# A change to a kernel

A Trainium2 kernel in Tile for eight cores. Each change is traced through the code before it is run; then its result is given, and at the end why.

## The inputs

From the reference program:

~~~python
D_MODEL = 2048
BATCH = 1
SEQ = 512
DEPTH = 1
HEAD_DIM = 64
N_HEADS_A = 16
N_HEADS_B = 16
N_KV_B = 2
REP_B = N_HEADS_B // N_KV_B
D_A = N_HEADS_A * HEAD_DIM
D_B = N_HEADS_B * HEAD_DIM
D_KV_B = N_KV_B * HEAD_DIM
D_MIX = D_A + D_B
IN_COLS = 3 * D_A + D_B + 2 * D_KV_B
N_ALIBI = N_HEADS_A + N_HEADS_B
DILATED_CFG = ((128, 1), (512, 4), (2048, 16))
SWA_WINDOW = 128
BLK = 128
D_FF = -(-(8 * D_MODEL) // (3 * 256)) * 256
EPS = 1e-6
kernel_name = "hybrid_dilated_swa_sink_alibi"
_drawn_inputs = setup_float32
def setup_float32(seed: int = 0) -> dict:
    key = jax.random.key(0)
    ks = jax.random.split(key, 12)
    f32 = jnp.float32
    x = jax.random.normal(ks[0], (BATCH, SEQ, D_MODEL), f32)
    attn_norm = 1.0 + 0.05 * jax.random.normal(ks[1], (DEPTH, D_MODEL), f32)
    w_in = jax.random.normal(ks[2], (DEPTH, D_MODEL, IN_COLS), f32) * D_MODEL ** -0.5
    sinks = 0.5 * jax.random.normal(ks[3], (DEPTH, N_HEADS_B), f32)
    out_norm_a = 1.0 + 0.05 * jax.random.normal(ks[4], (DEPTH, D_A), f32)
    out_norm_b = 1.0 + 0.05 * jax.random.normal(ks[5], (DEPTH, D_B), f32)
    w_out = jax.random.normal(ks[6], (DEPTH, D_MIX, D_MODEL), f32) * D_MIX ** -0.5
    ffn_norm = 1.0 + 0.05 * jax.random.normal(ks[7], (DEPTH, D_MODEL), f32)
    w_gate = jax.random.normal(ks[8], (DEPTH, D_MODEL, D_FF), f32) * D_MODEL ** -0.5
    w_up = jax.random.normal(ks[9], (DEPTH, D_MODEL, D_FF), f32) * D_MODEL ** -0.5
    w_down = jax.random.normal(ks[10], (DEPTH, D_FF, D_MODEL), f32) * D_FF ** -0.5
    final_norm = 1.0 + 0.05 * jax.random.normal(ks[11], (D_MODEL,), f32)
    return {"x": x, "attn_norm": attn_norm, "w_in": w_in, "sinks": sinks,
            "out_norm_a": out_norm_a, "out_norm_b": out_norm_b, "w_out": w_out,
            "ffn_norm": ffn_norm, "w_gate": w_gate, "w_up": w_up, "w_down": w_down,
            "final_norm": final_norm}
def setup_float32(seed=0):
    import zlib
    import numpy as np
    out = dict(_drawn_inputs(seed))
    spreads = {}
    factors = {}
    for name, (base, spread) in spreads.items():
        noise = np.random.default_rng([zlib.crc32(name.encode()), seed]).standard_normal(out[name].shape)
        drawn = base * np.exp(spread * noise) if base else spread * noise
        out[name] = __import__('jax').numpy.asarray(drawn.astype(out[name].dtype))
    for name, factor in factors.items():
        out[name] = (out[name] * factor).astype(out[name].dtype)
    return out
def setup_inputs():
    return {k: jnp.asarray(v).astype(jnp.bfloat16) for k, v in setup_float32(0).items()}
~~~

## The kernel

This version passes the check below.

~~~python
import contextlib
import numpy as np
from concourse import mybir
import concourse.bass as bass
from concourse.masks import make_identity
ALL = ("core_a", "core_b", "hbm")
BF = mybir.dt.bfloat16
F32 = mybir.dt.float32
ACT = mybir.ActivationFunctionType
ALU = mybir.AluOpType
AX = mybir.AxisListType
ET = mybir.EngineType
EPS = 1e-6
NEG = -1e30
D = 2048
def input_shard_spec():
    return {
        "sinks": (None, ALL),
        "out_norm_a": (None, ALL),
        "out_norm_b": (None, ALL),
        "w_out": (None, None, ALL),
        "ffn_norm": (None, ALL),
        "w_gate": (None, None, ALL),
        "w_up": (None, None, ALL),
        "w_down": (None, None, ALL),
        "final_norm": (ALL,),
    }
def tables():
    p = np.arange(128)[:, None]
    j = np.arange(512)[None, :]
    dist = 384 + p - j
    mult = ((dist <= 128).astype(np.float64) + (dist % 4 == 0) + (dist % 16 == 0)) * (dist >= 0)
    lnm = np.where(mult > 0, np.log(np.maximum(mult, 1e-9)), NEG).astype(np.float32)
    idx = np.arange(32, dtype=np.float64)
    s = np.exp2(-8.0 * (idx + 1.0) / 32)
    sa, sb = s[0::2], s[1::2]
    sl = np.stack([[-sa[2 * c], -sa[2 * c + 1], -sb[2 * c], -sb[2 * c + 1]] for c in range(8)])
    return lnm, np.broadcast_to(sl[:, None, :], (8, 128, 4)).astype(np.float32).copy()
def weave(dense, light):
    n, m = len(dense), len(light)
    i = 0
    for j, f in enumerate(light):
        f()
        upto = (j + 1) * n // m
        while i < upto:
            dense[i]()
            i += 1
    while i < n:
        dense[i]()
        i += 1
def kernel(tc, ins, outs):
    nc = tc.nc
    G = [list(range(8))]
    x = ins["x"][0]
    w_in = ins["w_in"][0]
    out = outs[0][0]
    lnm_np, sl_np = tables()
    lnm_d = nc.inline_tensor(lnm_np, name="lnm")
    sl_d = nc.inline_tensor(sl_np, name="slopes")
    def after(later, earlier):
        tc.add_manual_dep(later.ins, earlier.ins.name,
                          mybir.DependencyInfo(mybir.DependencyClass.Sync, mybir.DependencyReason.DATA), reason="order")
    with contextlib.ExitStack() as st:
        st.enter_context(tc.manual_schedule(engines={ET.PE, ET.DVE, ET.Activation, ET.Pool, ET.SP}))
        pool = st.enter_context(tc.sbuf_pool(name="sb", bufs=1))
        rot = st.enter_context(tc.sbuf_pool(name="rot", bufs=3))
        attn_cm = tc.sbuf_pool(name="attn", bufs=1, side="right")
        attn = attn_cm.__enter__()
        psum = st.enter_context(tc.psum_pool(name="ps", bufs=1))
        upl = st.enter_context(tc.sbuf_pool(name="upl", bufs=2))
        early_cm = tc.sbuf_pool(name="early", bufs=1)
        early = early_cm.__enter__()
        nbufs = {"mm": 3, "S": 2, "PT": 2, "po": 1}
        def bank(tag, shape, dt=F32):
            return psum.tile(shape, dt, tag=tag, name=tag, bufs=nbufs[tag])
        GX = pool.tile([128, 4, 8, 260], BF, name="GX")
        G2 = pool.tile([128, 4, 8, 258], BF, name="G2")
        AC = pool.tile([128, 2, 5, 8, 256], BF, name="AC")
        AR = pool.tile([128, 2, 4, 256], BF, name="AR")
        wd = pool.tile([128, 6, 8, 256], BF, name="wd")
        wdf = wd[:].rearrange("p j r f -> p (j r f)")
        acf = AC[:].rearrange("p h j r f -> p (h j r f)")
        xT = wdf[:, 0:8192].rearrange("p (k s) -> p k s", k=16)
        xs = [wdf[:, 8192:10240], wdf[:, 10240:12288], acf[:, 0:2048], acf[:, 2048:4096]]
        wkv = acf[:, 4096:8192].rearrange("p (k c) -> p k c", k=16)
        g2f = G2[:].rearrange("p t r f -> p (t r f)")
        X2 = GX[:].rearrange("p i r f -> p (i r f)")[:, 0:8256].rearrange("p (t r f) -> p t r f", t=4, r=8)
        cc = st.enter_context(
            tc.collective(replica_groups=G, shared_outs=[t[:] for t in (GX, G2, AC, AR)], sems=24)
        )
        sems = list(cc.sems)
        def bcast(dst, src, pattern, sizes=None):
            sem = sems.pop(0)
            inc = cc.remote_dma_broadcast_einops(dst.bitcast(F32), src.bitcast(F32), remote_sem=sem, repeat=pattern,
                                                 sizes=sizes)
            trig = cc.last_trigger
            cc.wait_inc(sem, inc, acquire=[dst])
            return trig
        xv = x.rearrange("(t p) d -> p t d", p=128)
        wA = [g2f[:, 4128 + 2048 * i:4128 + 2048 * i + 2048].rearrange("p (k c) -> p k c", k=16) for i in range(2)]
        wA.append(acf[:, 16896:18944].rearrange("p (k c) -> p k c", k=16))
        wA.append(acf[:, 10240:12288].rearrange("p (k c) -> p k c", k=16))
        wv = w_in.rearrange("(k p) c -> p k c", p=128)
        gains = early.tile([16, 128], BF, name="gains")
        gain2 = early.tile([4, 128], BF, name="gain2")
        aux = AR[:].rearrange("p h b f -> p (h b f)").bitcast(F32)
        lnm, dist = aux[:, 0:512], aux[:, 512:1024]
        slc = pool.tile([128, 4], F32, name="slc")
        snk = pool.tile([128, 2], BF, name="snk")
        def ld_x(t):
            nc.sync.dma_start(out=xs[t], in_=xv[:, t, :])
        def ld_wa(kc):
            for i in range(3):
                nc.sync.dma_start(out=wA[i][:, 4 * kc:4 * kc + 4, :],
                                  in_=wv[:, 4 * kc:4 * kc + 4, bass.ds(pid * 128 + 1024 * i, 128)])
        nc.scalar.dma_start(out=gains[0:16, :], in_=ins["attn_norm"][0].rearrange("(k p) -> k p", p=128))
        nc.scalar.dma_start(out=gain2[0:1, :], in_=ins["out_norm_a"][:, :])
        nc.scalar.dma_start(out=gain2[1:2, :], in_=ins["out_norm_b"][:, :])
        nc.scalar.dma_start(out=gain2[2:4, :], in_=ins["ffn_norm"][0].rearrange("(k p) -> k p", p=128))
        ld_x(0)
        ld_x(1)
        pid = nc.sync.partition_id()
        ld_wa(0)
        ld_wa(1)
        ld_wa(2)
        nc.sync.dma_start(out=lnm, in_=lnm_d[:, :])
        nc.sync.dma_start(out=slc[:], in_=sl_d[bass.ds(pid, 1), :, :].rearrange("o p f -> (o p) f"))
        nc.sync.dma_start(out=snk[:], in_=ins["sinks"][:, :].to_broadcast([128, 2]))
        ld_wa(3)
        for kc in range(2):
            nc.sync.dma_start(out=wkv[:, 8 * kc:8 * kc + 8, :], in_=wv[:, 8 * kc:8 * kc + 8, 4096:4352])
        for kc in range(2):
            nc.sync.dma_start(out=wA[3][:, 8 * kc:8 * kc + 8, :],
                              in_=wv[:, 8 * kc:8 * kc + 8, bass.ds(pid * 128 + 3072, 128)])
        ld_x(2)
        ld_x(3)
        wo = pool.tile([128, 16, 256], BF, name="wo")
        xo = pool.tile([128, 4, 256], BF, name="xo")
        gf = pool.tile([128, 256], BF, name="gf")
        def ld_wo(gate):
            for q in range(2):
                d = nc.sync.dma_start(out=wo[:, 8 * q:8 * q + 8, :],
                                      in_=ins["w_out"][0].rearrange("(k p) c -> p k c", p=128)[:, 8 * q:8 * q + 8, :])
                after(d, gate)
            nc.sync.dma_start(out=xo[:], in_=xv[:, :, bass.ds(pid * 256, 256)])
            nc.sync.dma_start(out=gf[:], in_=ins["final_norm"][:].rearrange("(o c) -> o c", o=1).to_broadcast([128, 256]))
        wgu = {}
        def load_up_block(b, p, gate, names=("w_gate", "w_up")):
            lo, hi = 256 * b, min(704, 256 * b + 256)
            for n in names:
                w = p.tile([128, 16, hi - lo], BF, name=f"{n}{b}", bufs=1)
                wgu[n, b] = w
                for q in range(2):
                    d = nc.sync.dma_start(out=w[:, 8 * q:8 * q + 8, :],
                                          in_=ins[n][0].rearrange("(k p) c -> p k c", p=128)[:, 8 * q:8 * q + 8, lo:hi])
                    if gate is not None:
                        after(d, gate)
        warm = pool.tile([128, 512], BF, name="warm")
        nc.vector.memset(warm[:], 0.5)
        idb = pool.tile([128, 128], BF, name="idb")
        make_identity(nc, idb[:])
        idf = pool.tile([128, 128], F32, name="idf")
        make_identity(nc, idf[:])
        onf = pool.tile([128, 128], F32, name="onf")
        nc.vector.memset(onf[:], 1.0)
        onb = pool.tile([128, 1], BF, name="onb")
        nc.vector.memset(onb[:], 1.0)
        mhalf = pool.tile([128, 4], F32, name="mhalf")
        nc.vector.memset(mhalf[:], -0.5)
        gc = pool.tile([128, 4], F32, name="gc")
        gcb = pool.tile([128, 16], BF, name="gcb")
        mhs = pool.tile([128, 1], F32, name="mhs")
        def rstd_from(dst, src, n):
            w = int(np.prod(dst.shape[1:]))
            nc.gpsimd.tensor_scalar(out=dst, in0=src, scalar1=1.0 / n, scalar2=EPS, op0=ALU.mult, op1=ALU.add)
            nc.gpsimd.tensor_tensor(out=dst, in0=dst, in1=mhalf[:, 0:w], op=ALU.pow)
        def bc_rows(dst, rstd, n):
            ps = bank("S", [128, 128 * n])
            for t in range(n):
                dg = rot.tile([128, 128], F32, name="dg")
                nc.vector.tensor_scalar(out=dg[:], in0=idf[:], scalar1=rstd[:, t:t + 1], scalar2=None, op0=ALU.mult)
                nc.tensor.matmul(ps[:, t * 128:(t + 1) * 128], onf[:], dg[:], start=True, stop=True)
            nc.scalar.copy(out=dst, in_=ps[:])
        nc.gpsimd.iota(dist, pattern=[[-1, 512]], base=384, channel_multiplier=1,
                       allow_small_or_imprecise_dtypes=True)
        mA = [attn.tile([128, 512], F32, name=f"mA{h}") for h in range(2)]
        mB = [attn.tile([128, 256], F32, name=f"mB{h}") for h in range(2)]
        nsk = pool.tile([128, 2], F32, name="nsk")
        LB0 = [attn.tile([128, 129], F32, name=f"LBz{h}") for h in range(2)]
        LB = [[attn.tile([128, 257], F32, name=f"LB{h}{i}") for i in range(2)] for h in range(2)]
        def biases():
            nc.vector.tensor_scalar(out=nsk[:], in0=snk[:], scalar1=-1.0, scalar2=None, op0=ALU.mult)
            for h in range(2):
                nc.vector.tensor_copy(out=LB0[h][:, 128:129], in_=nsk[:, h:h + 1])
                for i in range(2):
                    nc.vector.tensor_copy(out=LB[h][i][:, 256:257], in_=nsk[:, h:h + 1])
                nc.vector.scalar_tensor_tensor(out=mA[h][:], in0=dist, scalar=slc[:, h:h + 1], in1=lnm,
                                               op0=ALU.mult, op1=ALU.add)
                nc.gpsimd.tensor_scalar(out=mB[h][:], in0=dist[:, 256:512], scalar1=slc[:, 2 + h:3 + h], scalar2=None,
                                        op0=ALU.mult)
                nc.gpsimd.affine_select(out=mB[h][:], in_=mB[h][:], compare_op=ALU.is_ge, fill=NEG, base=128,
                                        pattern=[[-1, 256]], channel_multiplier=1)
                nc.gpsimd.affine_select(out=mB[h][:], in_=mB[h][:], compare_op=ALU.is_ge, fill=NEG, base=-1,
                                        pattern=[[1, 256]], channel_multiplier=-1)
        ssq = pool.tile([128, 4, 4], F32, name="ssq")
        rstd1 = pool.tile([128, 4], F32, name="rstd1")
        r1bc = attn.tile([128, 512], F32, name="r1bc")
        qT, kT, vA = [attn.tile([128, 512], BF, name=n) for n in ("qTa", "kTa", "vA")]
        qTb, kTb = [attn.tile([128, 512], BF, name=n) for n in ("qTb", "kTb")]
        vB = attn.tile([128, 256], BF, name="vB")
        acc = {}
        def x_tr(t, kh):
            def f():
                tp = bank("PT", [128, 8, 128], BF)
                for k in range(8):
                    nc.tensor.transpose(tp[:, k, :], xs[t][:, (8 * kh + k) * 128:(8 * kh + k + 1) * 128], idb[:])
                nc.vector.tensor_tensor(out=xT[:, 8 * kh:8 * kh + 8, t * 128:(t + 1) * 128], in0=tp[:],
                                        in1=gcb[:, 8 * kh:8 * kh + 8].unsqueeze(2).to_broadcast([128, 8, 128]),
                                        op=ALU.mult)
            return f
        def x_sq(t, q, n):
            w = D // n
            junk = acf[:, 14848:16896]
            nc.scalar.activation(out=junk[:, 0:w], in_=xs[t][:, q * w:(q + 1) * w], func=ACT.Square,
                                 accum_out=ssq[:, t, q:q + 1])
        def x_rstd(hf, n):
            ts = slice(2 * hf, 2 * hf + 2)
            if n == 1:
                rstd_from(rstd1[:, ts], ssq[:, ts, 0], D)
            else:
                nc.vector.reduce_sum(out=rstd1[:, ts], in_=ssq[:, ts, 0:n], axis=AX.X)
                rstd_from(rstd1[:, ts], rstd1[:, ts], D)
        def qkv_a(kc, hf):
            def f():
                if kc == 0:
                    acc["qk", hf] = bank("mm", [128, 2, 256])
                    acc["v", hf] = bank("mm", [128, 2, 128])
                qk, v = acc["qk", hf], acc["v", hf]
                for k in range(4 * kc, 4 * kc + 4):
                    r = xT[:, k, 256 * hf:256 * hf + 256]
                    nc.tensor.matmul(qk[:, 0, :], wA[0][:, k, :], r, start=k == 0, stop=k == 15, skip_group_check=True)
                    nc.tensor.matmul(qk[:, 1, :], wA[1][:, k, :], r, start=False, stop=k == 15, skip_group_check=True)
                    for t in range(2):
                        nc.tensor.matmul(v[:, t, :], xT[:, k, 256 * hf + t * 128:256 * hf + (t + 1) * 128],
                                         wA[2][:, k, :], start=(k == 0 and t == 0), stop=k == 15,
                                         skip_group_check=True)
                if kc == 3:
                    hs = slice(256 * hf, 256 * hf + 256)
                    nc.vector.scalar_tensor_tensor(out=qT[:, hs], in0=qk[:, 0, :], scalar=0.125, in1=r1bc[:, hs],
                                                   op0=ALU.mult, op1=ALU.mult)
                    nc.vector.tensor_tensor(out=kT[:, hs], in0=qk[:, 1, :], in1=r1bc[:, hs], op=ALU.mult)
                    for t in range(2):
                        nc.scalar.mul(vA[:, 256 * hf + t * 128:256 * hf + (t + 1) * 128], v[:, t, :],
                                      rstd1[:, 2 * hf + t:2 * hf + t + 1])
            return f
        wg = acf[:, 12288:14336].rearrange("p (k i c) -> p k i c", k=16, i=2)
        vTb = acf[:, 14336:14848]
        def kv_prep(kc):
            ks = slice(8 * kc, 8 * kc + 8)
            for i in range(2):
                nc.gpsimd.tensor_copy(out=wg[:, ks, i, :], in_=wkv[:, ks, bass.ds(grp * 64 + 128 * i, 64)])
        def kv(c, hf):
            def f():
                hs = slice(256 * hf, 256 * hf + 256)
                if c == 0:
                    acc["kv"] = bank("mm", [128, 256])
                p = acc["kv"]
                for k in range(8 * c, 8 * c + 8):
                    nc.tensor.matmul(p[:], wg[:, k, :, :].rearrange("p a b -> p (a b)"), xT[:, k, hs], start=k == 0,
                                     stop=k == 15)
                if c == 1:
                    nc.scalar.copy(out=vTb[64:128, hs], in_=p[64:128, :])
                    nc.vector.tensor_tensor(out=kTb[0:64, hs], in0=p[0:64, :], in1=r1bc[0:64, hs], op=ALU.mult)
                    nc.vector.tensor_copy(out=kTb[64:128, hs], in_=kTb[0:64, hs])
            return f
        def vb(hf):
            tp = bank("PT", [128, 2, 64], BF)
            for i in range(2):
                t = 2 * hf + i
                nc.tensor.transpose(tp[:, i, :], vTb[64:128, t * 128:(t + 1) * 128], idb[64:128, 64:128])
            for i in range(2):
                t = 2 * hf + i
                nc.scalar.mul(vB[:, t * 64:(t + 1) * 64], tp[:, i, :], rstd1[:, t:t + 1])
        def q_b(c, hf):
            def f():
                hs = slice(256 * hf, 256 * hf + 256)
                if c == 0:
                    acc["qb"] = bank("mm", [128, 256])
                for k in range(8 * c, 8 * c + 8):
                    nc.tensor.matmul(acc["qb"][:], wA[3][:, k, :], xT[:, k, hs], start=k == 0, stop=k == 15)
                if c == 1:
                    nc.vector.scalar_tensor_tensor(out=qTb[:, hs], in0=acc["qb"][:], scalar=0.125, in1=r1bc[:, hs],
                                                   op0=ALU.mult, op1=ALU.mult)
            return f
        trig = {}
        def attention(is_a, hf):
            q, k, v = (qT, kT, vA) if is_a else (qTb, kTb, vB)
            go, gcol = (0, 0) if is_a else (2, 1)
            st8 = {}
            def s1(t):
                def f():
                    k0 = 0 if is_a else max(0, t - 1)
                    nb = t + 1 - k0
                    nk = nb * 128
                    nm = rot.tile([128, 2], F32, name="nm", bufs=4)
                    ss = rot.tile([128, 2], F32, name="ss", bufs=4)
                    sps, Ls, Ps = [], [], []
                    for h in range(2):
                        hp = slice(64 * h, 64 * h + 64)
                        sp = bank("S", [128, 512])
                        nc.tensor.matmul(sp[:, 0:nk], q[hp, t * 128:(t + 1) * 128], k[hp, k0 * 128:k0 * 128 + nk],
                                         start=True, stop=True)
                        sps.append(sp)
                    for h in range(2):
                        if is_a:
                            L = attn.tile([128, 512], F32, name="L", bufs=3)
                            bias, init, ne = mA[h][:, 512 - nk:512], 3e38, nk
                        else:
                            L = LB0[h] if t == 0 else LB[h][t % 2]
                            bias, init, ne = mB[h][:, 256 - nk:256], nsk[:, h:h + 1], nk + 1
                        nc.vector.tensor_tensor_reduce(out=L[:, 0:nk], in0=sps[h][:, 0:nk], in1=bias, scale=-1.0,
                                                       scalar=init, op0=ALU.add, op1=ALU.min,
                                                       accum_out=nm[:, h:h + 1])
                        P = attn.tile([128, 513], BF, name="P", bufs=4)
                        nc.scalar.activation(out=P[:, 0:ne], in_=L[:, 0:ne], func=ACT.Exp, bias=nm[:, h:h + 1],
                                             scale=-1.0, accum_out=ss[:, h:h + 1])
                        Ps.append(P)
                    st8[t] = (k0, nb, nk, Ps, ss)
                return f
            def s1b(t):
                def f():
                    k0, nb, nk, Ps, ss = st8[t]
                    nc.vector.reciprocal(out=ss[:], in_=ss[:])
                    Pns = []
                    for h in range(2):
                        Pn = attn.tile([128, 512], BF, name="Pn", bufs=4)
                        nc.vector.tensor_scalar(out=Pn[:, 0:nk], in0=Ps[h][:, 0:nk], scalar1=ss[:, h:h + 1],
                                                scalar2=None, op0=ALU.mult)
                        Pns.append(Pn)
                    st8[t] = (k0, nb, nk, Pns)
                return f
            def s2(t):
                def f():
                    k0, nb, nk, Ps = st8[t]
                    pt = bank("PT", [128, 2, nk], BF)
                    for h in range(2):
                        for b in range(nb):
                            nc.tensor.transpose(pt[:, h, b * 128:(b + 1) * 128], Ps[h][:, b * 128:(b + 1) * 128], idb[:])
                    pts = attn.tile([128, 2, 512], BF, name="pts", bufs=2)
                    nc.vector.tensor_copy(out=pts[:, 0, 0:nk], in_=pt[:, 0, :])
                    nc.scalar.copy(out=pts[:, 1, 0:nk], in_=pt[:, 1, :])
                    st8[t] = (k0, nb, pts)
                return f
            def s3(t):
                def f():
                    k0, nb, pts = st8[t]
                    if t % 2 == 0:
                        st8["sq"] = attn.tile([128, 256], BF, name="sq", bufs=2)
                        st8["sd"] = attn.tile([128, 2, 130], BF, name="sd", bufs=4)
                    sq, sd = st8["sq"], st8["sd"]
                    po = bank("po", [128, 128])
                    for h in range(2):
                        hp = slice(64 * h, 64 * h + 64)
                        for b in range(nb):
                            kb = k0 + b
                            vv = (v[:, kb * 128 + 64 * h:kb * 128 + 64 * h + 64] if is_a
                                  else v[:, kb * 64:kb * 64 + 64])
                            nc.tensor.matmul(po[hp, :], vv, pts[:, h, b * 128:(b + 1) * 128], start=b == 0,
                                             stop=b == nb - 1)
                    i = t % 2
                    nc.scalar.activation(out=sq[:, 128 * i:128 * i + 128], in_=po[:], func=ACT.Square)
                    nc.vector.tensor_scalar(out=sd[:, i, 0:128], in0=po[:], scalar1=gc[:, gcol:gcol + 1], scalar2=None,
                                            op0=ALU.mult)
                return f
            def s4():
                sq, sd = st8["sq"], st8["sd"]
                pq = bank("po", [128, 2])
                for i in range(2):
                    nc.tensor.matmul(pq[:, i:i + 1], sq[:, 128 * i:128 * i + 128], onb[:], start=True, stop=True)
                nc.scalar.copy(out=sd[:, :, 128:130].bitcast(F32).rearrange("p t o -> p (t o)"), in_=pq[:])
                gw = GX[:, go + hf, :, :]
                trig[is_a, hf] = bcast(gw, sd[:].rearrange("p t f -> p (t f)"), "R p f -> S p R f")
            return {"s1": s1, "s1b": s1b, "s2": s2, "s3": s3, "s4": s4}
        x1 = pool.tile([128, 4, 256], F32, name="x1")
        rab = pool.tile([128, 2, 4], F32, name="rab")
        def w_out(hf):
            st8 = {}
            def part(t, i):
                def f():
                    if t % 2 == 0:
                        st8[i] = bank("mm", [128, 2, 256])
                    for r in range(8):
                        o = 130 * (t % 2)
                        nc.tensor.matmul(st8[i][:, t % 2, :], GX[:, 2 * i + hf, r, o:o + 128], wo[:, 8 * i + r, :], start=r == 0,
                                         stop=r == 7)
                return f
            def stats(i):
                def f():
                    for t in (2 * hf, 2 * hf + 1):
                        o = 130 * (t % 2) + 128
                        nc.vector.reduce_sum(out=rab[:, i, t:t + 1],
                                             in_=GX[:, 2 * i + hf, :, o:o + 2].bitcast(F32).rearrange("p r o -> p (r o)"), axis=AX.X)
                    ts = slice(2 * hf, 2 * hf + 2)
                    rstd_from(rab[:, i, ts], rab[:, i, ts], 1024)
                return f
            def fin_a(t):
                def f():
                    nc.vector.scalar_tensor_tensor(out=x1[:, t, :], in0=st8[0][:, t % 2, :], scalar=rab[:, 0, t:t + 1],
                                                   in1=xo[:, t, :], op0=ALU.mult, op1=ALU.add)
                return f
            def finx(t):
                def f():
                    x1b = rot.tile([128, 256], BF, name="x1b", bufs=2)
                    nc.vector.scalar_tensor_tensor(out=x1b[:], in0=st8[1][:, t % 2, :], scalar=rab[:, 1, t:t + 1],
                                                   in1=x1[:, t, :], op0=ALU.mult, op1=ALU.add)
                    st8["x", t] = x1b
                return f
            def fint(t):
                def f():
                    x1b = st8["x", t]
                    s2 = rot.tile([128, 258], BF, name="s2", bufs=4)
                    junk = rot.tile([128, 256], BF, name="junk", bufs=2)
                    nc.scalar.activation(out=junk[:, 0:256], in_=x1b[:], func=ACT.Square,
                                         accum_out=s2[:, 256:258].bitcast(F32))
                    tp = bank("PT", [128, 256], BF)
                    for c in range(2):
                        nc.tensor.transpose(tp[:, c * 128:(c + 1) * 128], x1b[:, c * 128:(c + 1) * 128], idb[:])
                    nc.vector.tensor_scalar(out=s2[:, 0:128], in0=tp[:, 0:128], scalar1=gc[:, 2:3],
                                            scalar2=None, op0=ALU.mult)
                    nc.vector.tensor_scalar(out=s2[:, 128:256], in0=tp[:, 128:256], scalar1=gc[:, 3:4],
                                            scalar2=None, op0=ALU.mult)
                    trig["x1", t] = bcast(G2[:, t, :, :], s2[:], "R p f -> S p R f")
                return f
            def finr(t):
                nc.vector.scalar_tensor_tensor(out=x1[:, t, :], in0=st8[1][:, t % 2, :], scalar=rab[:, 1, t:t + 1],
                                               in1=x1[:, t, :], op0=ALU.mult, op1=ALU.add)
            a, b = 2 * hf, 2 * hf + 1
            return {"A": [part(a, 0), part(b, 0)], "SA": stats(0), "FA": [fin_a(a), fin_a(b)], "SB": stats(1),
                    "B": [part(a, 1), part(b, 1)], "X": [finx(a), finx(b)], "T": [fint(a), fint(b)],
                    "R": lambda: (finr(a), finr(b))}
        rstd2 = pool.tile([128, 4], F32, name="rstd2")
        r2bc = pool.tile([128, 2, 256], F32, name="r2bc")
        def up_stats(hf):
            for t in (2 * hf, 2 * hf + 1):
                nc.vector.reduce_sum(out=rstd2[:, t:t + 1],
                                     in_=G2[:, t, :, 256:258].bitcast(F32).rearrange("p r o -> p (r o)"), axis=AX.X)
            ts = slice(2 * hf, 2 * hf + 2)
            rstd_from(rstd2[:, ts], rstd2[:, ts], D)
            bc_rows(r2bc[:, hf, :], rstd2[:, ts], 2)
        def up(j, hf):
            st8 = {}
            def rhs(k):
                return G2[:, 2 * hf:2 * hf + 2, k // 2, (k % 2) * 128:(k % 2) * 128 + 128]
            def mm(i, k0):
                def f():
                    if i == 0 and k0 == 0:
                        st8["p"] = bank("mm", [128, 2, 256] if j < 5 else [128, 1, 256])
                    w = wgu["wr"] if j == 5 else wgu[("w_gate", "w_up")[i], j // 2]
                    for k in range(k0, k0 + 8):
                        lw = w[:, k, :] if j == 5 else w[:, k, (j % 2) * 128:(j % 2) * 128 + 128]
                        nc.tensor.matmul(st8["p"][:, i, :].rearrange("p (t f) -> p t f", t=2), lw, rhs(k),
                                         start=k == 0, stop=k == 15)
                return f
            def fin():
                p = st8["p"]
                n = 128 if j < 5 else 64
                sl = upl.tile([128, 256], BF, name="sl")
                ac = upl.tile([128, 256], BF, name="ac", bufs=3)
                if j < 5:
                    gs = upl.tile([128, 2, 256], F32, name="gs")
                    nc.vector.tensor_tensor(out=gs[:], in0=p[:],
                                            in1=r2bc[:, hf:hf + 1, :].to_broadcast([128, 2, 256]), op=ALU.mult)
                    g, u = gs[:, 0, :], gs[:, 1, :]
                else:
                    gs = upl.tile([128, 2, 256], F32, name="gs")
                    nc.vector.tensor_tensor(out=gs[0:64, 0, :], in0=p[0:64, 0, :], in1=r2bc[0:64, hf, :], op=ALU.mult)
                    nc.vector.tensor_tensor(out=gs[0:64, 1, :], in0=p[64:128, 0, :], in1=r2bc[64:128, hf, :],
                                            op=ALU.mult)
                    g, u = gs[0:64, 0, :], gs[0:64, 1, :]
                nc.scalar.activation(out=sl[0:n], in_=g, func=ACT.Silu)
                nc.vector.tensor_tensor(out=ac[0:n], in0=sl[0:n], in1=u, op=ALU.mult)
                if j < 5:
                    bcast(AC[:, hf, j, :, :], ac[:], "R p f -> S p R f")
                else:
                    bcast(AR[:, hf, :, :], ac[0:64], "R (a b) f -> S (R a) b f", {"a": 16, "b": 4})
            ps = [mm(0, 0), mm(0, 8)] + ([mm(1, 0), mm(1, 8)] if j < 5 else [])
            last = ps.pop()
            return ps + [lambda: (last(), fin())]
        s3 = pool.tile([128, 4, 258], BF, name="s3")
        rf = pool.tile([128, 4], F32, name="rf")
        def down(t, lp, wd):
            pd = bank("mm", [128, 256])
            ts = slice((t % 2) * 128, (t % 2) * 128 + 128)
            for j in range(5):
                for r in range(8):
                    nc.tensor.matmul(pd[:], AC[:, t // 2, j, r, ts], wd[:, j, r, :], start=(j == 0 and r == 0), stop=False)
            for b in range(4):
                nc.tensor.matmul(pd[:], AR[:, t // 2, b, ts], wd[:, 5, b, :], start=False, stop=b == 3)
            x2 = lp.tile([128, 256], F32, name="x2")
            nc.vector.tensor_tensor(out=x2[:], in0=pd[:], in1=x1[:, t, :], op=ALU.add)
            junk = rot.tile([128, 256], BF, name="junk", bufs=2)
            nc.scalar.activation(out=junk[:, 0:256], in_=x2[:], func=ACT.Square, accum_out=s3[:, t, 256:258].bitcast(F32))
            nc.vector.tensor_tensor(out=s3[:, t, 0:256], in0=x2[:], in1=gf[:], op=ALU.mult)
            bcast(X2[:, t, :, :], s3[:, t, :], "R p f -> S p R f")
        def finish(t, lp):
            nc.vector.reduce_sum(out=rf[:, t:t + 1],
                                 in_=X2[:, t, :, 256:258].bitcast(F32).rearrange("p r o -> p (r o)"),
                                 axis=AX.X)
            rstd_from(rf[:, t:t + 1], rf[:, t:t + 1], D)
            ot = lp.tile([128, 8, 256], BF, name="ot")
            nc.vector.tensor_scalar(out=ot[:], in0=X2[:, t, :, 0:256], scalar1=rf[:, t:t + 1],
                                    scalar2=None, op0=ALU.mult)
            nc.sync.dma_start(out=out[t * 128:(t + 1) * 128, :], in_=ot[:].rearrange("p r c -> p (r c)"))
        def dummy(n):
            def f():
                ps = bank("po", [128, 512])
                for _ in range(n):
                    nc.tensor.matmul(ps[:], warm[:, 0:128], warm[:], start=True, stop=True)
            return f
        grp = nc.gpsimd.partition_id() // 4
        dummy(6)()
        gps = bank("S", [128, 16], BF)
        nc.tensor.transpose(gps[:], gains[:], idb[0:16, 0:16])
        nc.vector.tensor_copy(out=gcb[:], in_=gps[:])
        x_tr(0, 0)()
        x_sq(0, 0, 1)
        x_tr(0, 1)()
        x_tr(1, 0)()
        x_sq(1, 0, 1)
        x_tr(1, 1)()
        x_rstd(0, 1)
        gps2 = bank("S", [128, 4], BF)
        nc.tensor.transpose(gps2[:], gain2[:], idb[0:4, 0:4])
        nc.vector.tensor_copy(out=gc[:], in_=gps2[:])
        dummy(2)()
        qkv_a(0, 0)()
        dummy(2)()
        qkv_a(1, 0)()
        bc_rows(r1bc[:, 0:256], rstd1[:, 0:2], 2)
        dummy(2)()
        qkv_a(2, 0)()
        biases()
        dummy(2)()
        qkv_a(3, 0)()
        kv_prep(0)
        kv_prep(1)
        A = [attention(True, h) for h in range(2)]
        B = [attention(False, h) for h in range(2)]
        w0, w1 = w_out(0), w_out(1)
        def S(X, n, t):
            X[t // 2][n](t)()
        S(A, "s1", 0)
        S(A, "s1", 1)
        dummy(2)()
        S(A, "s1b", 0)
        S(A, "s2", 0)
        S(A, "s1b", 1)
        kv(0, 0)()
        S(A, "s3", 0)
        S(A, "s2", 1)
        kv(1, 0)()
        S(A, "s3", 1)
        vb(0)
        q_b(0, 0)()
        A[0]["s4"]()
        q_b(1, 0)()
        ld_wo(trig[True, 0])
        S(B, "s1", 0)
        x_tr(2, 0)()
        S(B, "s1", 1)
        S(B, "s1b", 0)
        S(B, "s2", 0)
        x_tr(2, 1)()
        S(B, "s1b", 1)
        S(B, "s3", 0)
        S(B, "s2", 1)
        x_sq(2, 0, 1)
        x_tr(3, 0)()
        x_tr(3, 1)()
        S(B, "s3", 1)
        qkv_a(0, 1)()
        B[0]["s4"]()
        x_sq(3, 0, 1)
        x_rstd(1, 1)
        load_up_block(0, pool, trig[False, 0])
        qkv_a(1, 1)()
        w0["SA"]()
        w0["A"][0]()
        w0["A"][1]()
        w0["FA"][0]()
        w0["FA"][1]()
        bc_rows(r1bc[:, 256:512], rstd1[:, 2:4], 2)
        qkv_a(2, 1)()
        qkv_a(3, 1)()
        S(A, "s1", 2)
        kv(0, 1)()
        w0["SB"]()
        w0["B"][0]()
        w0["B"][1]()
        w0["X"][0]()
        w0["X"][1]()
        S(A, "s1b", 2)
        kv(1, 1)()
        w0["T"][0]()
        w0["T"][1]()
        S(A, "s2", 2)
        S(A, "s1", 3)
        q_b(0, 1)()
        w0["R"]()
        S(A, "s3", 2)
        S(A, "s1b", 3)
        vb(1)
        q_b(1, 1)()
        S(A, "s2", 3)
        S(B, "s1", 2)
        S(A, "s3", 3)
        S(B, "s1b", 2)
        S(B, "s1", 3)
        A[1]["s4"]()
        load_up_block(1, pool, trig["x1", 1], ("w_gate",))
        load_up_block(1, pool, trig[True, 1], ("w_up",))
        S(B, "s2", 2)
        S(B, "s1b", 3)
        up_stats(0)
        U = {(j, h): up(j, h) for h in range(2) for j in range(6)}
        u = U[0, 0]
        u[0]()
        S(B, "s3", 2)
        S(B, "s2", 3)
        u[1]()
        S(B, "s3", 3)
        nc.scalar.activation(out=mhs[:], in_=onf[:, 0:1], func=ACT.Silu)
        u[2]()
        B[1]["s4"]()
        early_cm.__exit__(None, None, None)
        attn_cm.__exit__(None, None, None)
        lp = st.enter_context(tc.sbuf_pool(name="lp", bufs=2, side="right", reuse_waits="tile"))
        wgu["wr"] = wr = lp.tile([128, 16, 128], BF, name="wr", bufs=1)
        u[3]()
        w1["SA"]()
        w1["A"][0]()
        w1["A"][1]()
        w1["FA"][0]()
        w1["FA"][1]()
        for f in U[1, 0]:
            f()
        w1["SB"]()
        w1["B"][0]()
        w1["B"][1]()
        w1["X"][0]()
        w1["X"][1]()
        u = U[2, 0]
        u[0]()
        w1["T"][0]()
        w1["T"][1]()
        w1["R"]()
        u[1]()
        u[2]()
        u[3]()
        load_up_block(2, lp, trig["x1", 3])
        nc.gpsimd.tensor_copy(out=wr[:, :, 0:64], in_=wgu["w_gate", 2][:, :, 128:192])
        nc.gpsimd.tensor_copy(out=wr[:, :, 64:128], in_=wgu["w_up", 2][:, :, 128:192])
        wdv = ins["w_down"][0].rearrange("(r f) c -> r f c", r=8)
        for r in range(8):
            d = nc.sync.dma_start(out=wd[:, 0:5, r, :], in_=wdv[r, 0:640, :].rearrange("(j p) c -> p j c", p=128))
        for r in range(8):
            d = nc.sync.dma_start(out=wd[16 * r:16 * r + 16, 5, 0:4, :],
                                  in_=wdv[r, 640:704, :].rearrange("(a b) c -> a b c", b=4))
        for j in range(3, 6):
            for f in U[j, 0]:
                f()
            if j == 4:
                up_stats(1)
        for j in range(6):
            for f in U[j, 1]:
                f()
        for t in range(4):
            down(t, lp, wd)
            if t > 0:
                finish(t - 1, lp)
        finish(3, lp)
~~~

## The check

Each version is built for the chip and then run in the instruction-level simulator with its race detector on. The run must end, and the outputs must be finite and agree with the reference within bounds. A version can fail by a data race, a semaphore race, a deadlock, NaN or inf, wrong values, a read of memory that it has not written, or a refusal by the build. The simulator fills memory that was never written with NaN and refuses most reads of bytes that still belong to an earlier tile. Tile gives a tile its slot at its first write; tiles of one tag take their slots in the order in which the code first writes them, while other ready work may be reordered; a deadlock over slots is found when the kernel is built. The race detector takes semaphore waits and drains, with what follows from them, as order. Queue order serves between TensorE's matmuls and transposes, except in the row-tile case below; on another engine it does not order a compute instruction's write after an earlier compute instruction's read, whatever the distance. It also counts as data races, when nothing orders them, two engines on one PSUM bank and 32-partition quadrant, reads included; two matmuls from different row tiles of one tiling mode into one bank and quadrant; and two Pool instructions in which different Q7 cores both read or both write the same 16 partitions, the cores being counted from each operand's start partition. A wait on an engine's compute instruction covers its earlier compute instructions. Most reads of SBUF or PSUM bytes last written under another tensor's name are refused, padding included.

## Change 1, to the kernel above

~~~diff
--- before.py
+++ after.py
@@ -121,7 +121,9 @@
         ld_x(1)
         pid = nc.sync.partition_id()
         ld_wa(0)
+        ld_x(2)
         ld_wa(1)
+        ld_x(3)
         ld_wa(2)
         nc.sync.dma_start(out=lnm, in_=lnm_d[:, :])
         nc.sync.dma_start(out=slc[:], in_=sl_d[bass.ds(pid, 1), :, :].rearrange("o p f -> (o p) f"))
@@ -132,8 +134,6 @@
         for kc in range(2):
             nc.sync.dma_start(out=wA[3][:, 8 * kc:8 * kc + 8, :],
                               in_=wv[:, 8 * kc:8 * kc + 8, bass.ds(pid * 128 + 3072, 128)])
-        ld_x(2)
-        ld_x(3)
         wo = pool.tile([128, 16, 256], BF, name="wo")
         xo = pool.tile([128, 4, 256], BF, name="xo")
         gf = pool.tile([128, 256], BF, name="gf")
@@ -234,7 +234,7 @@
             def f():
                 if kc == 0:
                     acc["qk", hf] = bank("mm", [128, 2, 256])
-                    acc["v", hf] = bank("mm", [128, 2, 128])
+                    acc["v", hf] = bank("po" if hf else "mm", [128, 2, 128])
                 qk, v = acc["qk", hf], acc["v", hf]
                 for k in range(4 * kc, 4 * kc + 4):
                     r = xT[:, k, 256 * hf:256 * hf + 256]
@@ -347,8 +347,7 @@
                         for b in range(nb):
                             nc.tensor.transpose(pt[:, h, b * 128:(b + 1) * 128], Ps[h][:, b * 128:(b + 1) * 128], idb[:])
                     pts = attn.tile([128, 2, 512], BF, name="pts", bufs=2)
-                    nc.vector.tensor_copy(out=pts[:, 0, 0:nk], in_=pt[:, 0, :])
-                    nc.scalar.copy(out=pts[:, 1, 0:nk], in_=pt[:, 1, :])
+                    (nc.scalar.copy if t == 3 and is_a else nc.vector.tensor_copy)(out=pts[:, :, 0:nk], in_=pt[:])
                     st8[t] = (k0, nb, pts)
                 return f
             def s3(t):
@@ -369,8 +368,7 @@
                                              stop=b == nb - 1)
                     i = t % 2
                     nc.scalar.activation(out=sq[:, 128 * i:128 * i + 128], in_=po[:], func=ACT.Square)
-                    nc.vector.tensor_scalar(out=sd[:, i, 0:128], in0=po[:], scalar1=gc[:, gcol:gcol + 1], scalar2=None,
-                                            op0=ALU.mult)
+                    nc.scalar.mul(sd[:, i, 0:128], po[:], gc[:, gcol:gcol + 1])
                 return f
             def s4():
                 sq, sd = st8["sq"], st8["sd"]
@@ -532,15 +530,23 @@
         gps2 = bank("S", [128, 4], BF)
         nc.tensor.transpose(gps2[:], gain2[:], idb[0:4, 0:4])
         nc.vector.tensor_copy(out=gc[:], in_=gps2[:])
-        dummy(2)()
         qkv_a(0, 0)()
+        x_tr(2, 0)()
+        x_tr(2, 1)()
+        x_sq(2, 0, 1)
         dummy(2)()
         qkv_a(1, 0)()
         bc_rows(r1bc[:, 0:256], rstd1[:, 0:2], 2)
-        dummy(2)()
+        x_tr(3, 0)()
+        x_tr(3, 1)()
+        x_sq(3, 0, 1)
+        qkv_a(0, 1)()
+        x_rstd(1, 1)
+        qkv_a(1, 1)()
         qkv_a(2, 0)()
         biases()
-        dummy(2)()
+        qkv_a(2, 1)()
+        bc_rows(r1bc[:, 256:512], rstd1[:, 2:4], 2)
         qkv_a(3, 0)()
         kv_prep(0)
         kv_prep(1)
@@ -551,7 +557,7 @@
             X[t // 2][n](t)()
         S(A, "s1", 0)
         S(A, "s1", 1)
-        dummy(2)()
+        qkv_a(3, 1)()
         S(A, "s1b", 0)
         S(A, "s2", 0)
         S(A, "s1b", 1)
@@ -563,79 +569,69 @@
         vb(0)
         q_b(0, 0)()
         A[0]["s4"]()
+        ld_wo(trig[True, 0])
         q_b(1, 0)()
-        ld_wo(trig[True, 0])
         S(B, "s1", 0)
-        x_tr(2, 0)()
         S(B, "s1", 1)
+        kv(0, 1)()
         S(B, "s1b", 0)
         S(B, "s2", 0)
-        x_tr(2, 1)()
         S(B, "s1b", 1)
+        kv(1, 1)()
         S(B, "s3", 0)
         S(B, "s2", 1)
-        x_sq(2, 0, 1)
-        x_tr(3, 0)()
-        x_tr(3, 1)()
+        S(A, "s1", 2)
+        q_b(0, 1)()
         S(B, "s3", 1)
-        qkv_a(0, 1)()
+        vb(1)
+        S(A, "s1b", 2)
+        q_b(1, 1)()
         B[0]["s4"]()
-        x_sq(3, 0, 1)
-        x_rstd(1, 1)
         load_up_block(0, pool, trig[False, 0])
-        qkv_a(1, 1)()
+        S(A, "s2", 2)
+        S(A, "s1", 3)
         w0["SA"]()
         w0["A"][0]()
         w0["A"][1]()
         w0["FA"][0]()
         w0["FA"][1]()
-        bc_rows(r1bc[:, 256:512], rstd1[:, 2:4], 2)
-        qkv_a(2, 1)()
-        qkv_a(3, 1)()
-        S(A, "s1", 2)
-        kv(0, 1)()
+        S(A, "s3", 2)
+        S(A, "s1b", 3)
+        S(A, "s2", 3)
         w0["SB"]()
         w0["B"][0]()
         w0["B"][1]()
         w0["X"][0]()
         w0["X"][1]()
-        S(A, "s1b", 2)
-        kv(1, 1)()
+        S(A, "s3", 3)
+        S(B, "s1", 2)
         w0["T"][0]()
         w0["T"][1]()
-        S(A, "s2", 2)
-        S(A, "s1", 3)
-        q_b(0, 1)()
         w0["R"]()
-        S(A, "s3", 2)
-        S(A, "s1b", 3)
-        vb(1)
-        q_b(1, 1)()
-        S(A, "s2", 3)
-        S(B, "s1", 2)
-        S(A, "s3", 3)
-        S(B, "s1b", 2)
-        S(B, "s1", 3)
         A[1]["s4"]()
         load_up_block(1, pool, trig["x1", 1], ("w_gate",))
         load_up_block(1, pool, trig[True, 1], ("w_up",))
+        S(B, "s1b", 2)
+        S(B, "s1", 3)
         S(B, "s2", 2)
         S(B, "s1b", 3)
+        S(B, "s3", 2)
+        S(B, "s2", 3)
+        S(B, "s3", 3)
+        nc.scalar.activation(out=mhs[:], in_=onf[:, 0:1], func=ACT.Silu)
+        dummy(2)()
+        B[1]["s4"]()
         up_stats(0)
         U = {(j, h): up(j, h) for h in range(2) for j in range(6)}
         u = U[0, 0]
         u[0]()
-        S(B, "s3", 2)
-        S(B, "s2", 3)
         u[1]()
-        S(B, "s3", 3)
-        nc.scalar.activation(out=mhs[:], in_=onf[:, 0:1], func=ACT.Silu)
         u[2]()
-        B[1]["s4"]()
         early_cm.__exit__(None, None, None)
         attn_cm.__exit__(None, None, None)
         lp = st.enter_context(tc.sbuf_pool(name="lp", bufs=2, side="right", reuse_waits="tile"))
         wgu["wr"] = wr = lp.tile([128, 16, 128], BF, name="wr", bufs=1)
+        load_up_block(2, lp, trig[False, 1])
         u[3]()
         w1["SA"]()
         w1["A"][0]()
@@ -657,12 +653,12 @@
         u[1]()
         u[2]()
         u[3]()
-        load_up_block(2, lp, trig["x1", 3])
         nc.gpsimd.tensor_copy(out=wr[:, :, 0:64], in_=wgu["w_gate", 2][:, :, 128:192])
         nc.gpsimd.tensor_copy(out=wr[:, :, 64:128], in_=wgu["w_up", 2][:, :, 128:192])
         wdv = ins["w_down"][0].rearrange("(r f) c -> r f c", r=8)
         for r in range(8):
             d = nc.sync.dma_start(out=wd[:, 0:5, r, :], in_=wdv[r, 0:640, :].rearrange("(j p) c -> p j c", p=128))
+            after(d, trig["x1", 3])
         for r in range(8):
             d = nc.sync.dma_start(out=wd[16 * r:16 * r + 16, 5, 0:4, :],
                                   in_=wdv[r, 640:704, :].rearrange("(a b) c -> a b c", b=4))
~~~

### Trace

1. The diff, in order.
 - `ld_x(2)`, `ld_x(3)` move up the SP queue; they write `xs[2]`, `xs[3]` = `acf` 0:4096 in AC.
 - `acc["v", 1]` moves from tag `mm` (3 banks) to `po` (1 bank).
 - s2 evacuates `pt` in one instruction, on ACT for A t=3 and on DVE otherwise.
 - s3 forms `sd` with `nc.scalar.mul` on ACT.
 - The half-1 transposes, `x_sq(2)`, `x_sq(3)`, `x_rstd(1, 1)`, qkv, kv and q_b move ahead; several `dummy` calls go, and one `dummy(2)` is placed before `B[1]["s4"]`.
 - `ld_wo` moves before `q_b(1, 0)`; the half-1 attention steps interleave with w0.
 - `load_up_block(2, lp, ...)` moves up, its gate now `trig[False, 1]`; the first `wd` loads gain `after(d, trig["x1", 3])`.

2. Early x loads. `xs[2]` is elements 0:2048 and `xs[3]` 2048:4096; `wkv` is 4096:8192, `wA[3]` 10240:12288, `wg` 12288:14336, `vTb` 14336:14848, `junk` 14848:16896, `wA[2]` 16896:18944. All are disjoint. `pid` is defined before `ld_wa(0)`. Nothing else touches 0:4096 until remote AC writes of half 0, j=0 and j=1, so the move itself is clean.

3. Can a peer write AC j=0 while `xs[2]` is still being read? A peer sends AC j=0 from `U[0, 0]`, whose matmuls read G2 t=0,1, including this core's piece, sent by `trig["x1", t] = bcast(...)` in w0's T. That is written after `x_tr(2, *)`, `x_sq(2)`, `x_tr(3, *)`, `x_sq(3)` on PE and ACT, and `s2` is produced by ACT and by DVE after a PE transpose. A wait on an engine's compute instruction covers its earlier compute instructions, so the reads precede the send. `wA[0]`, `wA[1]` lie in G2 4128:8224, which are t=2,3; peers write those after receiving this core's half-1 attention, which follows `qkv_a(3, 1)`. `wg`, `vTb` and `wA[3]` are covered by the same chain through B half 1.

4. Do the mm banks deadlock? First writes: `qkv_a(0, 0)` takes qk0 and v0, `qkv_a(0, 1)` takes qk1. That is three of three. The next mm tile is `kv(0, 0)`, written after `qkv_a(3, 0)` has freed qk0 and v0 and `qkv_a(3, 1)` has freed qk1. Later kv, qb, then w0's `st8[0]`, `st8[1]` follow; `q_b(1, 1)` closes before w0 A, and `w0["R"]` frees `st8[1]` before `u[0]`. At most two are live there.

5. po has one bank. v1 is open from `qkv_a(0, 1)` to `qkv_a(3, 1)`. Any po user written between? The list is `x_rstd`, `qkv_a(1, 1)`, `qkv_a(2, 0)`, `biases`, `qkv_a(2, 1)`, `bc_rows` (tag S), `qkv_a(3, 0)`, `kv_prep`, and two s1 (tag S). None. The `dummy(2)` stands before `qkv_a(1, 0)`, ahead of v1; the next po user is A s3(0), after v1's two `nc.scalar.mul` reads. The size [128, 2, 128] F32 is 1 KiB, within a bank.

6. Accumulation. v has `start=(k == 0 and t == 0)`; as the Trainium skill's PSUM page states, that clears the bits of the whole bank in the written quadrants, so t=1's first matmul overwrites. No other matmul enters that bank meanwhile. qk1 is in its own bank, and the interleaved half-0 and half-1 groups sit in separate banks.

7. Readiness of half-1 operands. `rstd1[:, 2:4]` comes from `x_rstd(1, 1)` after both `x_sq`; `bc_rows(r1bc[:, 256:512], ...)` precedes `qkv_a(3, 1)`, `kv(1, 1)` and `q_b(1, 1)`. `vb(1)` follows `kv(1, 1)`. A s1(2) follows `qkv_a(3, 1)`; B s1(2) follows `q_b(1, 1)`. `acc["kv"]` and `acc["qb"]` are re-bound only after their previous c == 1 call.

8. Operand rules. For A t=3, `pt` is [128, 2, 512] BF, 2 KiB, one bank; ACT may read PSUM at 2-byte dtype, and the output is SBUF. At t=0, `pt` [128, 2, 128] matches `pts[:, :, 0:128]`. `nc.scalar.mul(sd[:, i, 0:128], po[:], gc[:, gcol:gcol + 1])` has an F32 [128, 1] scale, written from `gps2` before any attention. `sd` columns 128:130 are still written in s4 before the send.

9. Attention slots. P has 4: A0, A1 fill four; `s1b` of both frees them before B s1(0). B0, B1 fill four, and A s1(2) is written after both B `s1b`. A s1(3) follows A `s1b(2)`. B s1(2) follows A `s1b(3)`; B s1(3) follows B `s1b(2)`. pts has 2: at each s2 at most one earlier pts lacks its s3. `sq` (2) and `sd` (4) are taken in order A0, B0, A1, B1. PT and S tiles are each read promptly.

10. Semaphores. 4 attention sends, 4 x1, 12 up, 4 X2 equal `sems=24`. Pop order is A0, B0, x1 0, x1 1, A1, B1, the same on each core. Each gate exists before use: `trig["x1", 1]` and `trig[True, 1]` precede load 1, `trig[False, 1]` precedes load 2, and `trig["x1", 3]` precedes the wd loads.

11. The earlier load into `lp`. lp reuses attn bytes, and the load is now written soon after the send of B half 1's `sd`. Does a trigger mean the source was read? Its issue alone does not. But the pool has `reuse_waits="tile"`, and source reads of a broadcast count as accesses: `ac` has `bufs=3`, and `U[3, 0]` rewrites `U[0, 0]`'s slot with no received data between, which needs that tracking. Remaining attn readers (PE, DVE, ACT, Pool) are all written earlier. The SP queue waits only on earlier work, and wr's Pool copies still follow the load.

12. `wd` loads cover `xT`, `xs[0]`, `xs[1]` in the same tile, whose readers are ahead in the code. The second loop lacks the explicit gate but writes only block j=5, elements 10240:11264, last read by `x_tr(1, *)` and `x_sq(1)`; Tile tracks that tile. The final `dummy(2)` takes po after B s3(3) and before s4, with no tile held across it.

13. Weighing. No slot cycle, unordered access or illegal operand appeared. The riskiest new access is the block-2 load over attn bytes; its gate, a Sync dependency on `trig[False, 1]`, and the tracking of the broadcast's source read close it. The second is v1 on the single po bank, closed by the placement of `qkv_a(3, 1)` before the first s3. The forecast is a pass.

Verdict before the run: it passes the check (chance of passing: 86 in 100).

### Result

The version passed the check.

## Why change 1 passed

A near version deadlocked:

~~~text
concourse.bass_interp.DeadlockException: Deadlock detected!
Tile mm_353 (needed by I-356, InstMatmult from kernel.py::244) is waiting for a slot of tag 'mm' (without tag= or offset=, a tile's tag is its name) of pool 'ps' (bufs=3); all of that tag's slots are held by mm_265, mm_266, mm_352.
If the tiles on a line above must be live at the same time, raise bufs= for their tag or give some of them another tag.
Core 0, ins I-357, InstMatmult from kernel.py::244 deadlocked waiting for instruction I-356, InstMatmult from kernel.py::244 to start in instruction I-357
[cut]
~~~

From that version to this one:

~~~diff
--- before.py
+++ after.py
@@ -235,5 +235,5 @@
                 if kc == 0:
                     acc["qk", hf] = bank("mm", [128, 2, 256])
-                    acc["v", hf] = bank("mm", [128, 2, 128])
+                    acc["v", hf] = bank("po" if hf else "mm", [128, 2, 128])
                 qk, v = acc["qk", hf], acc["v", hf]
                 for k in range(4 * kc, 4 * kc + 4):
@@ -556,5 +556,4 @@
         def S(X, n, t):
             X[t // 2][n](t)()
-        dummy(1)()
         S(A, "s1", 0)
         S(A, "s1", 1)
~~~

Running `qkv_a(0, 1)` while half 0 is still accumulating needs four open groups: qk and v of half 0, qk and v of half 1. Tag `mm` has three banks (`nbufs = {"mm": 3, ...}`). In this order half 1's matmuls start after `qkv_a(1, 0)`, while half 0's banks are not released before the evacuations in `qkv_a(3, 0)`. The line that keeps it right is `acc["v", hf] = bank("po" if hf else "mm", [128, 2, 128])`: the fourth group goes to the otherwise idle `po` bank. The only `po` users nearby are the `dummy` written before `qkv_a(1, 0)` and, later, s3 of attention A, written after `qkv_a(3, 1)` has read v.

The near version takes that tile from `mm`. Its message says mm_353 waits while mm_265, mm_266 and mm_352 hold all three slots. By the diff's line numbers, line 244 is the v matmul of `qkv_a`, and `mm` has no user before `qkv_a(0, 0)`, so mm_353 is half 1's v and the holders are half 0's qk and v, then half 1's qk. PE issues in written order, so the matmul that needs mm_353 stands before the half-0 matmuls whose evacuation would free a slot. The deciding rule is the slot rule in the message, bufs=3 for tag `mm`. The other differing line, a dropped `dummy(1)()` before `S(A, "s1", 0)`, is on `po` and is not named by the part of the message shown. With v of half 1 now on `po`, that dummy would have stood before `qkv_a(3, 1)`; that combination is not run.

On a chip. No chip run of this version is shown, and a pass in the simulator leaves that open.

The trace in hindsight. The forecast was right. Steps 4 and 5 decided it: three `mm` tiles taken of three, the fourth on `po`, and no `po` user between `qkv_a(0, 1)` and `qkv_a(3, 1)`. Step 12 is slightly wide in "elements 10240:11264, last read by `x_tr(1, *)` and `x_sq(1)`": block j=5 is 5 × 8 × 256 = 10240 to 12288, and the loop writes `0:4` of r, 4 × 256 = 1024 elements, so 10240:11264 is the written part, and it lies in `xs[1]`, where `x_tr(1, 0)` and `x_sq(1)` read it and `x_tr(1, 1)` does not. Step 11 is false in "with no received data between": w1 reads received GX between `U[0, 0]` and `U[3, 0]`; but peers send that GX before their own `U[0, 0]`, so it does not show that this core's `ac` was read, and the need for tracking stands. Step 11 inferred the protection of `sd` from `reuse_waits="tile"`, whose workings are not printed; the pass settles that doubt for the simulator only.

To carry over. When two accumulation phases are interleaved so that their PSUM tiles overlap in life, count the open tiles per tag against its bufs, and for a tile moved to another tag that has only one slot, as `po` here, check that no user of that tag is written between its first matmul and its last read.
